# A change to a kernel

A Trainium2 kernel in raw Bass. Each change is traced through the code before it is run; then its result is given, and at the end why.

## The inputs

From the reference program:

~~~python
D_MODEL = 1024
BATCH = 1
SEQ = 1024
DEPTH = 1
MEM_LEN = 256
EXPAND = 2
D_MIX = EXPAND * D_MODEL
GLA_HEADS = 4
GLA_HEAD_K = 128
GLA_HEAD_V = 256
GLA_KEY_WIDTH = GLA_HEADS * GLA_HEAD_K
GLA_VAL_WIDTH = GLA_HEADS * GLA_HEAD_V
GLA_LOWRANK = 16
GLA_GATE_TAU = 16.0
HGRN_HEADS = 4
HGRN_HEAD_DIM = 128
HGRN_WIDTH = HGRN_HEADS * HGRN_HEAD_DIM
LB_FLOOR = 1e-30
XATTN_HEADS = 4
XATTN_HEAD_DIM = 128
XATTN_WIDTH = XATTN_HEADS * XATTN_HEAD_DIM
SPLIT_SIZES = (GLA_KEY_WIDTH, GLA_KEY_WIDTH, GLA_VAL_WIDTH, GLA_LOWRANK,
               HGRN_WIDTH, HGRN_WIDTH, HGRN_WIDTH,
               XATTN_WIDTH,
               D_MIX)
D_IN_PROJ = 6160
CHUNK = 16
NORM_EPS = 1e-6
PLE_DIM = 256
CHUNK_2 = 128
A_GROUPS = 8
A_GROUP_DIM = D_MODEL // A_GROUPS
A_WIDTH = A_GROUPS * A_GROUP_DIM
B_HEADS = 8
B_QK_DIM = 64
B_V_DIM = 2 * B_QK_DIM
B_QK_WIDTH = B_HEADS * 2 * B_QK_DIM
B_WIDTH = B_HEADS * B_V_DIM
Q_BLOCK = 128
ROPE_THETA = 10000.0
LN_EPS = 1e-5
RMS_EPS = 1e-5
def setup_inputs(seed=0):
    out = dict(first_inputs(seed))
    for name, value in second_inputs(seed + 1).items():
        if name != "x":
            out[name + "_2"] = value
    return out
def setup_inputs(seed=0):
    import zlib
    import numpy as np
    out = dict(_drawn_inputs(seed))
    spreads = {}
    factors = {'gla_b_gate': 3.449,
     'a_ln_g_2': 35.718,
     'a_ln_b_2': 64.0,
     'a_b_s_2': 8.0,
     'b_lam_q1_2': 3.693,
     'b_lam_k1_2': 8.0,
     'b_lam_q2_2': 64.0,
     'b_lam_k2_2': 64.0,
     'b_subln_g_2': 8.0}
    for name, (base, spread) in spreads.items():
        noise = np.random.default_rng([zlib.crc32(name.encode()), seed]).standard_normal(out[name].shape)
        drawn = base * np.exp(spread * noise) if base else spread * noise
        out[name] = __import__('jax').numpy.asarray(drawn.astype(out[name].dtype))
    for name, factor in factors.items():
        out[name] = (out[name] * factor).astype(out[name].dtype)
    return out
~~~

## The kernel

This version passes the check below. Parts that the changes do not touch are left out, as marked.

~~~python
from contextlib import ExitStack
import concourse.bass as bass
import concourse.mybir as mybir
import numpy as np
F32 = mybir.dt.float32
F32R = mybir.dt.float32r
I32 = mybir.dt.int32
ACT = mybir.ActivationFunctionType
ALU = mybir.AluOpType
AX = mybir.AxisListType
P = 128
TOK = 1024
D = 1024
KT = D // P
NT = TOK // P
HALF = 512
CB = 256
SLOTS = 4
MEM = 256
MT = MEM // P
# ... lines 21 to 24 left out
HEADS = 4
LEVELS = 7
CH = HALF // P
# ... lines 28 to 40 left out
Q1, K1, HQ, HF, XQ, GATE = 0, 512, 1024, 1536, 2048, 2560
# ... lines 42 to 45 left out
NORM, MEMN, GLAB, HLB, GLAN, HGN, XAN, SUBG, E1, E2, ROOT = 0, 8, 16, 20, 24, 26, 27, 28, 29, 30, 31
def build(nc, I, out):
    def dram(name, shape):
        return nc.dram_tensor(name, shape, F32, kind="Internal").ap()
    feat1 = dram("feat1", [ROWS1, TOK])
# ... lines 51 to 55 left out
    mixT = dram("mixT", [2 * D, TOK])
# ... lines 57 to 59 left out
    ybT = dram("ybT", [D, TOK])
    prodB = dram("prodB", [D, TOK])
    ctx = ExitStack()
    with ctx:
        def sb(name, shape, dt=F32, where=ctx):
            return where.enter_context(nc.sbuf_tensor(name, shape, dt))
        def sem(name):
            return ctx.enter_context(nc.semaphore(name))
        ident = sb("ident", [P, P])
        causal = sb("causal", [P, P])
        cols = sb("cols", [P, 32])
        lbc = sb("lbc", [P, 8, HEADS])
        lst = sb("lst", [P, NT, 16])
        small = sb("small", [P, 64])
        at_hi = sb("at_hi", [P, KT, TOK], F32R)
        at_lo = sb("at_lo", [P, KT, TOK], F32R)
# ... lines 76 to 80 left out
            x0 = sb("x0", [P, NT, D], F32, own)
# ... lines 82 to 95 left out
        with ExitStack() as own:
# ... lines 97 to 106 left out
            rkT = sb("rec_kT", [P, 2, P], F32, own)
# ... lines 108 to 123 stand in the diff
                fill = sb("fill", [P, 2, TOK], F32, part)
# ... lines 125 to 130 stand in the diff
                peg = sb("ple_gate", [P, 2, HALF], F32, part)
                mpb = sb("merge_b", [P, 2, HALF], F32, part)
# ... lines 133 to 167 left out
        ps_gemm = [bank(0)[:, 0, :], bank(1)[:, 0, :]]
        ps_a = bank(2, 2)
        ps_b = bank(4, 2)
        ps_6, ps_7 = bank(6)[:, 0, :], bank(7)[:, 0, :]
        ps_fill = [ps_a[:, 0, :], ps_a[:, 1, :], ps_b[:, 0, :], ps_b[:, 1, :]]
        credits = {}
        def credited(name, engine, credit):
            s = sem(name)
            credits.setdefault(engine, []).append((s, credit))
            return s
# ... lines 178 to 183 left out
        tile_done = credited("tile_done", "pe", 8)
        tile_out = credited("tile_out", "act", 2)
# ... lines 186 to 188 left out
        fill_tp = sem("fill_tp")
# ... lines 190 to 195 stand in the diff
            ins.then_inc(step, 1)
            dve.wait_ge(step, dve_steps[0])
        def phase_end(eng, n):
            eng.drain().then_inc(phase, 1)
            eng.wait_ge(phase, 5 * n)
        def root(pool, to, of, eps, sem_, between):
            shape = list(of.shape)
            pool.tensor_tensor(to, of, cols[:, eps:eps + 1].broadcast_to(shape), ALU.add).then_inc(sem_, 1)
            pool.wait_ge(sem_, between)
            pool.tensor_tensor(to, to, cols[:, ROOT:ROOT + 1].broadcast_to(shape), ALU.pow).then_inc(sem_, 1)
        class Segment:
            g, u = 0, 0
            def __init__(self, n, form, func, dest, at, scale=1.0):
                self.n, self.form, self.func, self.dest, self.at, self.scale = n, form, func, dest, at, scale
                self.place(Segment.g, Segment.u, 2, 0)
                Segment.g += n
                Segment.u += n if func is not None else 0
                self.u_end = Segment.u
            def place(self, g, u, stride, it0):
                self.first, self.stride = g, stride
                self.g0, self.u0, self.at0 = g - it0 * stride, u - it0 * stride, self.at - it0 * 2 * CB
        def alternate(segs, it0):
            g, u = segs[0].first, segs[0].u0
            for n, s in enumerate(segs):
                s.place(g + 2 * n, u + 2 * n, 2 * len(segs), it0)
            return segs
        Segment.g = Segment.u = 0
        gemm1 = [
# ... lines 224 to 226 left out
            Segment(2, "F", ACT.Copy, feat1, HQ),
            Segment(6, "T", ACT.Copy, tok1, 0),
# ... lines 229 to 235 stand in the diff
        ]
        def load_pair(sp, pair):
            for b in range(2):
                row = sp.snap(pair * (2 * P) + b * P)
                sp.wait_ge(w_split, pair * 2 + (b + 1))
                sp.dma_start(w_raw[:, b, :, :].rearrange("p k n -> p (k n)"),
                             I["weights"][bass.ds(row, P), :]).then_inc(w_loaded[b], 16)
        def gemm_sp(sp, segs):
            with sp.Fori(segs[0].first // 2 + 1, min((segs[-1].first + segs[-1].n) // 2 + 1, TOTAL_BLOCKS // 2)) as pair:
                load_pair(sp, pair)
# ... lines 246 to 249 left out
        def low_of(pool, segs):
            with pool.Fori(segs[0].first // 2 + 1, min((segs[-1].first + segs[-1].n) // 2 + 1, TOTAL_BLOCKS // 2)) as it:
                for b in range(2):
                    split_low(pool, it, b)
# ... lines 254 to 257 left out
        PARTS = 4
# ... lines 259 to 283 left out
        def gemm_pe(pe, segs):
            for s in segs:
                with pe.Fori(0, s.n // 2) as it:
                    for b in range(2):
                        for i in range(4):
                            for part in range(PARTS):
                                gemm_part(pe, s, it, b, i, part)
# ... lines 291 to 305 left out
        def gemm_act(act, segs):
            for s in segs:
                with act.Fori(0, s.n // 2) as it:
                    for b in range(2):
                        if s.func is not None:
                            for i in range(4):
                                evacuate(act, s, it, b, i)
                        if s is not gemm_last[-1]:
# ... lines 314 to 320 stand in the diff
                for n in range(self.cuts[slot], self.cuts[slot + 1]):
                    pair, b, i, part = n // (8 * PARTS), n // (4 * PARTS) % 2, n // PARTS % 4, n % PARTS
                    gemm_part(pe, self.segs[pair], it, b, i, part)
            def tiles(self, slot):
                return range(self.cuts[slot] // PARTS, self.cuts[slot + 1] // PARTS)
# ... lines 326 to 334 stand in the diff
                        split_low(pool, it * len(self.segs) + (self.segs[0].g0 // 2 + n // 8 + 1), n // 4 % 2)
# ... lines 336 to 341 stand in the diff
            Beside(2, 4, [Segment(4, "F", ACT.Copy, feat2, ZA), Segment(4, "T", ACT.Copy, tok2, PG)], SLOT_SHARES),
            Beside(4, 8, [Segment(8, "F", ACT.Copy, feat2, GA)], SLOT_SHARES),
        )
        gemm_b = [Segment(4, "F", ACT.Copy, prodB, 0)]
        beside_mixing = Beside(0, NT // 4, gemm_b, [1] * 4)
# ... lines 347 to 368 stand in the diff
            sem(n) for n in ("scaled", "mem_tp", "mem_ev", "mem_prod", "mem_out"))
        def p0_sp(sp):
            sp.dma_start(mem_in[:], I["mem"].rearrange("(t p) d -> p t d", p=P)).then_inc(mem_ld, 16)
            for to, of in ((ident, "ident"), (cols, "cols"), (causal, "causal")):
                sp.dma_start(to[:], I[of]).then_inc(consts_in, 16)
# ... lines 374 to 381 stand in the diff
                sp.wait_ge(mem_prod, 2 * n + 2)
                sp.dma_start(w_mem[:, n, :, :].rearrange("p k n -> p (k n)"),
                             I["w_mem"][(n + 2) * P:(n + 3) * P, :]).then_inc(memw_ld[n], 16)
# ... lines 385 to 387 left out
            sp.wait_ge(mem_st, 32)
# ... lines 389 to 395 stand in the diff
                                     scale=D ** -0.5, accum_out=small[:, t:t + 1]).then_inc(ss_done, 1)
            act.wait_ge(consts_in, 48)
            for k in range(KT):
                act.wait_ge(mem_tp, k + 1)
                nc.scalar.activation(mem_t[:, k, :], ps_fill[k % 4][:, 0:MEM], ACT.Copy,
                                     scale=cols[:, MEMN + k:MEMN + k + 1]).then_inc(mem_ev, 1)
            for n in range(2 * KT):
                act.wait_ge(fill_tp, n + 1)
                nc.scalar.activation(at_hi[:, n % KT, n // KT * HALF:(n // KT + 1) * HALF], ps_fill[n % 4], ACT.Copy,
                                     scale=cols[:, NORM + n % KT:NORM + n % KT + 1]).then_inc(fill_hi, 1)
# ... lines 406 to 631 left out
        r_on = credited("r_on", "act", 1)
# ... lines 633 to 638 stand in the diff
        gla = Mixer(2, 1.0 / TAU, feat1[Q1:, :], feat1[K1:, :], 0)
        hgrn = Mixer(1, 1.0, feat1[HQ - HEADS * P:, :], hgk, HEADS * P)
# ... lines 641 to 670 left out
        def p2_sp(sp):
            load_gates(sp, 0, 0)
            sp.dma_start(reset[:], I["reset"].partition_broadcast(P)).then_inc(r_const, 16)
            load_qk(sp, 0, gla, 0)
            load_gates(sp, 0, 1)
            sp.dma_start(lmask[:].rearrange("p l n -> p (l n)"), I["lmask"]).then_inc(r_const, 16)
# ... lines 677 to 680 left out
# ... lines 681 to 686 stand in the diff
                sp.wait_ge(r_Z, head * 8 + 4)
                sp.wait_ge(r_sc, head * 8 + 4)
# ... lines 689 to 694 stand in the diff
            load_gate(sp, head, mixer, 1)
            store_mixed(sp, head, mixer, 0)
            if after:
# ... lines 698 to 701 left out
                load_values(sp, head + 1, after, 1)
            sp.wait_ge(r_mx, head * 8 + (8 + 1))
# ... lines 704 to 709 stand in the diff
        def unit_tokens(u):
            return slice(u * UNIT, (u + 1) * UNIT)
# ... lines 712 to 776 left out
        def head_dve_rec(dve, head, mixer, after):
            w = mixer.nv * P
            for c in range(NT):
# ... lines 780 to 785 left out
                if c < NT - 1:
                    dve.wait_ge(r_kv, head * 7 + (c + 2))
                    dve.wait_ge(r_o, head * 8 + (c + 1 + 8))
                    if c == 0:
                        nc.vector.tensor_copy(rS[:, 0:w], ps_6[:, 0:w]).then_inc(r_S, 1)
                    else:
                        nc.vector.scalar_tensor_tensor(rS[:, 0:w], rS[:, 0:w], rdec[:, c:c + 1], ps_6[:, 0:w],
# ... lines 793 to 798 stand in the diff
# ... lines 799 to 803 left out
            nc.vector.tensor_reduce(rsc[:, c % 2, :], rM[:].rearrange("p l n -> p n l"), AX.X, ALU.add).then_inc(r_R, 1)
# ... lines 805 to 820 left out
        def head_act_rec(act, head, mixer, after):
            w = mixer.nv * P
            for c in range(NT):
# ... lines 824 to 830 left out
                nc.scalar.activation(rjunk[:, 0:w], ps_b[:, 1, 0:w], ACT.Square, scale=w ** -0.5,
                                     accum_out=small[:, c:c + 1]).then_inc(r_ss, 1)
                act.wait_ge(r_rs, head * 16 + (2 * c + 2))
# ... lines 834 to 839 stand in the diff
            nc.scalar.activation(rkT[:, c % 2, :], ps_b[:, 0, 0:P], ACT.Copy).then_inc(r_kTe, 1)
# ... lines 841 to 843 left out
        def head_pe_rec(pe, head, mixer, after):
            w = mixer.nv * P
            for c in range(NT):
                u, tok = c // 2, slice(c % 2 * P, (c % 2 + 1) * P)
# ... lines 848 to 872 left out
        def rec_products(pe, head, c):
            u, tok = c // 2, slice(c % 2 * P, (c % 2 + 1) * P)
# ... lines 875 to 881 left out
            nc.tensor.matmul(ps_a[:, 1, 3 * P:4 * P], rk[:, here], rq[:, here], start=True, stop=True).then_inc(r_sc, 1)
# ... lines 883 to 990 stand in the diff
                    sp.wait_ge(fill_lo, before + k - 1)
                sp.dma_start(fill[:, k % 2, :], src[k * P:(k + 1) * P, :]).then_inc(fill_in[k % 2], 16)
        def fill_high(act, loads):
            for k in range(KT):
                act.wait_ge(fill_in[k % 2], 16 * ((loads + k) // 2 + 1))
                nc.scalar.activation(at_hi[:, k, :], fill[:, k % 2, :], ACT.Copy).then_inc(fill_hi, 1)
        def fill_low(dve, before):
            for k in range(KT):
                dve.wait_ge(fill_hi, before + k + 1)
# ... lines 1000 to 1024 stand in the diff
                                     accum_out=small[:, t:t + 1]).then_inc(n_ss, 1)
            for n in range(2 * KT):
# ... lines 1027 to 1057 stand in the diff
        d_const, d_in, d_in_v = sem("d_const"), sem("d_in"), sem("d_in_v")
# ... lines 1059 to 1077 left out
        DSCALE = DK ** -0.5
# ... lines 1079 to 1114 left out
        def p8_pool(pool):
            pool.wait_ge(d_taba, 3)
            rope(pool, dk, dtk, d_rk, 0)
            for gemm in beside_attention:
                with pool.Fori(gemm.h0, min(gemm.h1, B_HEADS - 1)) as it:
                    head_pool(pool, gemm, it, False)
            head_pool(pool, gemm, B_HEADS - 1, True)
# ... lines 1122 to 1312 left out
        def p7_sp(sp):
            for to, of in ((sws[:].rearrange("p g n -> p (g n)"), I["ws"]), (swm[:], I["wmask"]),
                           (sbs[:].rearrange("p g n -> p (g n)"), I["bs"].partition_broadcast(P)),
# ... lines 1316 to 1322 stand in the diff
                    row = sp.snap(it * (4 * P) + j * P)
                    sp.wait_ge(s_p, n + 1)
                    sp.wait_ge(s_y, n + 1)
                    sp.dma_start(sv[:, j % 2, :], tok2[bass.ds(row, P), VA:VA + D]).then_inc(s_in_v[j % 2], 16)
                    for to, at in ((su, UA), (sz, ZA)):
                        sp.dma_start(to[:, j % 2], feat2[at:at + D, bass.ds(row, P)].rearrange("(g p) n -> p g n", p=P)
                                     ).then_inc(s_in_u[j % 2], 16)
# ... lines 1330 to 1336 stand in the diff
                    act.wait_ge(s_in_u[j % 2], it * 64 + 32 * (j // 2 + 1))
# ... lines 1338 to 1346 left out
        def p7_pool(pool):
            with pool.Fori(0, LOOP) as it:
                for j in range(4):
                    pool.wait_ge(s_st1, it * 16 + (4 * j + 2))
                    root(pool, small[:, 2:3], small[:, 1:2], E2, s_rs, it * 8 + (2 * j + 1))
                    beside_mixing.lows(pool, it, j)
# ... lines 1353 to 1386 left out
        def p7_pe(pe):
            pe.wait_ge(fill_lo, FILLED3 + KT)
            pe.wait_ge(s_ws, 1)
            with pe.Fori(0, LOOP) as it:
                for j in range(4):
                    beside_mixing.products(pe, it, j)
                    pe.wait_ge(s_vn, it * 8 + (2 * j + 1))
                    pe.wait_ge(s_y, it * 4 + (j + 2))
                    for g in range(8):
                        last = nc.tensor.matmul(ps_a[:, g // 4, (g % 4) * P:(g % 4 + 1) * P], sv[:, j % 2, g * P:(g + 1) * P],
                                                sws[:, g, :], start=True, stop=True)
                    last.then_inc(s_p, 1)
# ... lines 1399 to 1469 left out
        def p9_dve(dve):
            s = gemm_a[0]
            with dve.Fori(0, 2) as it:
                for n in range(8):
# ... lines 1474 to 1483 left out
                    dve.wait_ge(tile_out, it * 8 + (4 * s.g0 + n + 3))
                    nc.vector.tensor_tensor(to, a, b, ALU.add).then_inc(m_out, 1)
                    dve.wait_ge(m_sum, it * 16 + (2 * n + 2))
                    x = X[:, n, bass.ds(it * HALF, HALF)]
                    nc.vector.scalar_tensor_tensor(x, x, ALPHA, e, ALU.mult, ALU.add).then_inc(e_out, 1)
# ... lines 1489 to 1503 stand in the diff
                        for t in (2 * (n - 5), 2 * (n - 5) + 1):
# ... lines 1505 to 1535 left out
        def _(sp):
# ... lines 1537 to 1540 left out
            phase_end(sp, 2)
# ... lines 1542 to 1559 stand in the diff
            give_credits(pool, "pool")
# ... lines 1561 to 1563 left out
            phase_end(pool, 2)
# ... lines 1565 to 1582 stand in the diff
            give_credits(act, "act")
# ... lines 1584 to 1586 left out
            phase_end(act, 2)
# ... lines 1588 to 1602 stand in the diff
            give_credits(dve, "dve")
# ... lines 1604 to 1607 left out
# ... lines 1608 to 1621 stand in the diff
# ... lines 1622 to 1626 left out
# ... lines 1627 to 1641 stand in the diff
# ... lines 1642 to 1657 left out
    weights = np.concatenate([blocks(w) for w in (
        main[:, 2560:3072], main[:, 0:1024], main[:, 2048:2560],
        main[:, 1024:2048], main[:, 3072:],
        a["w_out"][0][:D], a["w_out"][0][D:],
        w2[:, 3072:7168],
        w2[:, 1024:1536], w2[:, 0:512], w2[:, 1536:2048], w2[:, 512:1024],
# ... lines 1664 to 1690 left out
    feed, I = {}, {}
# ... lines 1692 to 1694 left out
        I[name] = nc.dram_tensor(f"in_{name}", v.shape, mybir.dt.from_np(v.dtype), kind="ExternalInput").ap()
# ... lines 1696 to 1699 left out
~~~

## The check

Each version is built for the chip and then run in the instruction-level simulator with its race detector on. The run must end, and the outputs must be finite and agree with the reference within bounds. A version can fail by a data race, a semaphore race, a deadlock, NaN or inf, wrong values, a read of memory that it has not written, or a refusal by the build. The simulator fills memory that was never written with NaN and refuses most reads of bytes that still belong to an earlier tile. The race detector takes semaphore waits and drains, with what follows from them, as order. Queue order serves between TensorE's matmuls and transposes, except in the row-tile case below; on another engine it does not order a compute instruction's write after an earlier compute instruction's read, whatever the distance. It also counts as data races, when nothing orders them, two engines on one PSUM bank and 32-partition quadrant, reads included; two matmuls from different row tiles of one tiling mode into one bank and quadrant; and two Pool instructions in which different Q7 cores both read or both write the same 16 partitions, the cores being counted from each operand's start partition. A wait on an engine's compute instruction covers its earlier compute instructions. Most reads of SBUF or PSUM bytes last written under another tensor's name are refused, padding included.

## Change 1, to the kernel above

~~~diff
--- before.py
+++ after.py
@@ -108,16 +108,7 @@
             ron = sb("rec_on", [P, 2, 2 * P], F32, own)
             rjunk = sb("rec_junk", [P, 2 * P], F32, own)
             rmx = sb("rec_mx", [P, 2, HALF], F32, own)
-        with ExitStack() as own:
-            cmk = sb("ca_mk", [P, HEADS, MEM], F32, own)
-            cmv = sb("ca_mv", [P, MT, HEADS * P], F32, own)
-            cq = sb("ca_q", [P, TOK], F32, own)
-            cg = sb("ca_gate", [P, TOK], F32, own)
-            cp = sb("ca_p", [P, CH, MEM], F32, own)
-            cpT = sb("ca_pT", [P, CH, MT, P], F32, own)
-            con = sb("ca_on", [P, CH, P], F32, own)
-            cjunk = sb("ca_junk", [P, CH, P], F32, own)
-            cmx = sb("ca_mx", [P, TOK], F32, own)
+            rfill = sb("rec_fill", [P, TOK], F32, own)
         with ExitStack() as own:
             X = sb("X", [P, NT, D], F32, own)
             with ExitStack() as part:
@@ -125,6 +116,17 @@
                 bc = sb("bc", [P, 2, D], F32, part)
                 xj = sb("xj", [P, D], F32, part)
                 branch = sb("branch", [P, KT, TOK], F32, part)
+            with ExitStack() as part:
+                sb("place_of_fill3", [P, 2, TOK], F32, part)
+                cmk = sb("ca_mk", [P, HEADS, MEM], F32, part)
+                cmv = sb("ca_mv", [P, MT, HEADS * P], F32, part)
+                cq = sb("ca_q", [P, 2, TOK], F32, part)
+                cg = sb("ca_gate", [P, 2, TOK], F32, part)
+                cp = sb("ca_p", [P, CH, MEM], F32, part)
+                cpT = sb("ca_pT", [P, CH, MT, P], F32, part)
+                con = sb("ca_on", [P, CH, P], F32, part)
+                cjunk = sb("ca_junk", [P, CH, P], F32, part)
+                cmx = sb("ca_mx", [P, 2, TOK], F32, part)
             with ExitStack() as part:
                 pT = sb("pT", [P, 2, TOK], F32, part)
                 wple = sb("wple", [P, 2, HALF], F32, part)
@@ -190,6 +192,7 @@
         fill_hi = sem("fill_hi")
         fill_lo = sem("fill_lo")
         step = sem("step")
+        FILLED0, FILLED1, FILLED2, FILLED3 = 2 * KT, 3 * KT, 4 * KT, 6 * KT
         dve_steps = [0]
         def link(dve, ins):
             dve_steps[0] += 1
@@ -229,7 +232,7 @@
             Segment(2, "F", ACT.Copy, feat1, XQ),
             Segment(8, "F", ACT.Silu, feat1, GATE),
         ]
-        gemm_out = [[Segment(4, "T", None, None, 0)] for h in range(2)]
+        gemm_out = [[Segment(4, "T", None, None, 0)], [Segment(2, "T", None, None, c) for c in (0, 2 * CB)]]
         gemm2 = [
             Segment(12, "T", ACT.Copy, tok2, QH),
             Segment(4, "F", ACT.Silu, feat2, ZB),
@@ -314,7 +317,7 @@
                             split_high(act, s, it, b)
         class Beside:
             def __init__(self, h0, h1, segs, shares):
-                self.h0, self.h1, self.segs = h0, h1, alternate(segs, h0)
+                self.h0, self.h1, self.segs = h0, h1, alternate(segs, h0) if len(segs) > 1 or h0 else segs
                 self.parts = len(segs) * 8 * PARTS
                 self.cuts = [round(self.parts * sum(shares[:n]) / sum(shares)) for n in range(len(shares) + 1)]
             def products(self, pe, it, slot):
@@ -326,9 +329,13 @@
             def results(self, act, it, slot):
                 for n in self.tiles(slot):
                     s, b, i = self.segs[n // 8], n // 4 % 2, n % 4
-                    evacuate(act, s, it, b, i)
+                    if s.func is not None:
+                        evacuate(act, s, it, b, i)
                     if i == 3:
                         split_high(act, s, it, b)
+            def sums(self, dve, it, slot):
+                for n in self.tiles(slot):
+                    sum_tile(dve, self.segs[n // 8], it, n // 4 % 2, n % 4)
             def lows(self, pool, it, slot):
                 for n in self.tiles(slot):
                     if n % 4 == 3:
@@ -336,6 +343,7 @@
             def weights(self, sp, it):
                 for n in range(len(self.segs)):
                     load_pair(sp, it * len(self.segs) + (self.segs[0].g0 // 2 + n + 1))
+        beside_cross = Beside(0, HEADS // 2, gemm_out[0], [3, 2, 3] * 4)
         SLOT_SHARES = [6] + sum([[1.5 + 0.25 * qb, 1.5] for qb in range(NT)], []) + [3]
         beside_attention = (
             Beside(0, 2, [Segment(4, "T", ACT.Copy, tok2, VA), Segment(4, "F", ACT.Copy, feat2, UA)], SLOT_SHARES),
@@ -347,22 +355,23 @@
         gemm_a = [Segment(4, "F", None, None, 0)]
         gemm_last = [Segment(2, "T", None, None, c) for c in (0, 2 * CB)]
         assert Segment.g == TOTAL_BLOCKS
+        def sum_tile(dve, s, it, b, i):
+            dve.wait_ge(tile_done, it * 8 + (4 * (s.g0 + b) + i + 9))
+            x = X[:, 2 * i:2 * i + 2, bass.ds(it * (2 * CB) + (s.at0 + b * CB), CB)]
+            nc.vector.tensor_tensor(x, ps_gemm[i % 2].rearrange("p (t n) -> p t n", t=2), x, ALU.add).then_inc(tile_out, 1)
         def gemm_dve_add(dve, segs):
             for s in segs:
                 with dve.Fori(0, s.n // 2) as it:
                     for b in range(2):
                         for i in range(4):
-                            dve.wait_ge(tile_done, it * 8 + (4 * (s.g0 + b) + i + 9))
-                            x = X[:, 2 * i:2 * i + 2, bass.ds(it * (2 * CB) + (s.at0 + b * CB), CB)]
-                            nc.vector.tensor_tensor(x, ps_gemm[i % 2].rearrange("p (t n) -> p t n", t=2), x,
-                                                    ALU.add).then_inc(tile_out, 1)
+                            sum_tile(dve, s, it, b, i)
         def all_stored(eng, segs):
             for n in range(SLOTS):
                 eng.wait_ge(stored[n], 16 * (segs[-1].u_end + 1))
         def all_products(eng, segs):
             eng.wait_ge(tile_done, 4 * (segs[-1].first + segs[-1].n) + 8)
         consts_in, mem_ld, ss_done, rs_done = (sem(n) for n in ("consts_in", "mem_ld", "ss_done", "rs_done"))
-        x_ld = [sem(f"x_ld{t}") for t in range(NT)]
+        x_ld = [sem(f"x_ld{t}") for t in range(NT // 2)]
         memw_ld = [sem("memw_ld0"), sem("memw_ld1")]
         mem_st = sem("mem_st")
         scaled, mem_tp, mem_ev, mem_prod, mem_out = (
@@ -374,8 +383,9 @@
             for n in range(2):
                 sp.dma_start(w_mem[:, n, :, :].rearrange("p k n -> p (k n)"),
                              I["w_mem"][n * P:(n + 1) * P, :]).then_inc(memw_ld[n], 16)
-            for t in range(NT):
-                sp.dma_start(x0[:, t, :], I["x"][t * P:(t + 1) * P, :]).then_inc(x_ld[t], 16)
+            for t in range(0, NT, 2):
+                sp.dma_start(x0[:, t:t + 2, :], I["x"][t * P:(t + 2) * P, :].rearrange("(t p) d -> p t d", p=P)
+                             ).then_inc(x_ld[t // 2], 16)
             with sp.Fori(0, 1) as pair:
                 load_pair(sp, pair)
             for n in range(2):
@@ -389,7 +399,7 @@
         def p0_act(act):
             junk = stage[:].rearrange("p (a b) n -> p a (b n)", a=2)
             for t in range(MT + NT):
-                act.wait_ge(mem_ld if t < MT else x_ld[t - MT], 16)
+                act.wait_ge(mem_ld if t < MT else x_ld[(t - MT) // 2], 16)
                 if t >= 2:
                     act.wait_ge(ss_done, t - 1)
                 nc.scalar.activation(junk[:, t % 2], mem_in[:, t, :] if t < MT else x0[:, t - MT, :], ACT.Square,
@@ -633,6 +643,7 @@
         r_F = credited("r_F", "pe", 2)
         r_mx = credited("r_mx", "dve", 1)
         r_st = credited("r_st", "sp", 16)
+        r_fill = sem("r_fill")
         class Mixer:
             def __init__(self, nv, scale, q, k, at):
                 self.nv, self.scale, self.q, self.k, self.at = nv, scale, q, k, at
@@ -681,6 +692,8 @@
             every_head(sp, head_sp)
             sp.wait_ge(r_st, 16 * (2 * 2 * HEADS + 1))
         def head_sp(sp, head, mixer, after):
+            if mixer is hgrn:
+                fill_gla(sp, head, 0)
             if after:
                 sp.wait_ge(r_E, head * 16 + 8)
                 load_gates(sp, head + 1, 0)
@@ -689,6 +702,9 @@
                 load_qk(sp, head + 1, after, 0)
                 sp.wait_ge(r_E, head * 16 + 16)
                 load_gates(sp, head + 1, 1)
+            if mixer is hgrn:
+                fill_gla(sp, head, 1)
+            if after:
                 sp.wait_ge(r_o, head * 8 + (4 + 8))
                 load_values(sp, head + 1, after, 0)
             sp.wait_ge(r_mx, head * 8 + (4 + 1))
@@ -704,6 +720,25 @@
             if after:
                 load_gate(sp, head + 1, after, 0)
             store_mixed(sp, head, mixer, 1)
+        FILL_OF = FILLED0 - 2 * HEADS
+        def fill_part(eng, head, p):
+            k = 2 * head - 2 * HEADS + p if isinstance(head, int) else eng.snap(head * 2 - 2 * HEADS + p)
+            return bass.ds(k, 1)
+        def fill_gla(sp, head, p):
+            row = 2 * (head - HEADS) * P + p * P if isinstance(head, int) else sp.snap(head * (2 * P) - 2 * HEADS * P + p * P)
+            sp.wait_ge(r_st, 16 * (2 * HEADS + 1))
+            sp.wait_ge(fill_lo, head * 2 + (FILL_OF + p))
+            sp.dma_start(rfill[:], mixT[bass.ds(row, P), :]).then_inc(r_fill, 16)
+        def fill_gla_high(act, head, p):
+            act.wait_ge(r_fill, head * 32 + (16 * p + 16 - 32 * HEADS))
+            nc.scalar.activation(at_hi[:, fill_part(act, head, p), :].rearrange("p o n -> p (o n)"), rfill[:],
+                                 ACT.Copy).then_inc(fill_hi, 1)
+        def fill_gla_low(dve, head, p):
+            k = fill_part(dve, head, p)
+            dve.wait_ge(fill_hi, head * 2 + (FILL_OF + p + 1))
+            nc.vector.tensor_tensor(at_lo[:, k, :].rearrange("p o n -> p (o n)"), rfill[:],
+                                    at_hi[:, k, :].rearrange("p o n -> p (o n)").bitcast(F32),
+                                    ALU.subtract).then_inc(fill_lo, 1)
         def block_halves(ap, s):
             v = ap.rearrange("p (n a s) -> p n a s", a=2, s=s)
             return v[:, :, 0, :], v[:, :, 1, :]
@@ -793,6 +828,8 @@
                                                        ALU.mult, ALU.add).then_inc(r_S, 1)
                 if c:
                     gated(dve, head, mixer, c - 1)
+                if mixer is hgrn and c in (3, 7):
+                    fill_gla_low(dve, head, c // 4)
             gated(dve, head, mixer, NT - 1)
         def rec_scores(dve, head, c):
             dve.wait_ge(r_sc, head * 8 + (c + 1))
@@ -834,6 +871,8 @@
                 act.wait_ge(r_F, head * 8 + (c + 1))
                 nc.scalar.activation(ron[:, c % 2, 0:w], ps_b[:, 1, 0:w], ACT.Copy,
                                      scale=small[:, 8 + c:9 + c]).then_inc(r_on, 1)
+                if mixer is hgrn and c in (2, 6):
+                    fill_gla_high(act, head, c // 4)
         def rec_keys(act, head, c):
             act.wait_ge(r_kt, head * 7 + (c + 1))
             act.wait_ge(r_kv, head * 7 + (max(c - 1, 0) + 1))
@@ -883,108 +922,134 @@
             if c < NT - 1:
                 pe.wait_ge(r_kTe, head * 7 + (c + 1))
                 nc.tensor.transpose(ps_b[:, 0, 0:P], rZ[:, u, KS, tok], ident[:]).then_inc(r_kt, 1)
-        c_in, c_nm, c_r, c_t, c_te, c_o, c_ss, c_f, c_F = (
-            sem(n) for n in ("c_in", "c_nm", "c_r", "c_t", "c_te", "c_o", "c_ss", "c_f", "c_F"))
-        c_s, c_rs, c_mem = sem("c_s"), sem("c_rs"), sem("c_mem")
+        c_in, c_mem = [sem("c_in0"), sem("c_in1")], sem("c_mem")
+        c_nm, c_r, c_t, c_te, c_o, c_ss, c_f, c_F = (
+            sem(n) for n in ("c_nm", "c_r", "c_t", "c_te", "c_o", "c_ss", "c_f", "c_F"))
+        c_s, c_rs = sem("c_s"), sem("c_rs")
         c_e = credited("c_e", "act", 4)
         c_on = credited("c_on", "dve", 1)
-        c_mx = credited("c_mx", "dve", 1)
-        c_st = credited("c_st", "sp", 16)
+        c_mx = credited("c_mx", "dve", 4)
+        c_st = credited("c_st", "act", 32)
+        x_in, bc_in, x2_st = sem("x_in"), sem("bc_in"), sem("x2_st")
         C_AT = GATE + 3 * 512
         XSCALE = P ** -0.5
+        PAIRS = HEADS // 2
+        def halves():
+            return [(j, hf, 2 * j + hf) for j in range(2) for hf in range(2)]
         def p3_sp(sp):
             sp.dma_start(cmk[:].rearrange("p h m -> p (h m)"), mk_dram).then_inc(c_mem, 16)
             sp.dma_start(cmv[:].rearrange("p t n -> p (t n)"), mv_dram).then_inc(c_mem, 16)
-            with sp.Fori(0, HEADS) as it:
-                row = sp.snap(it * P)
-                sp.wait_ge(c_mx, it * 2 + 1)
-                sp.dma_start(cq[:], feat1[XQ:XQ + 512, :][bass.ds(row, P), :]).then_inc(c_in, 16)
-                sp.dma_start(cg[:], feat1[C_AT:C_AT + 512, :][bass.ds(row, P), :]).then_inc(c_in, 16)
-                sp.wait_ge(c_mx, it * 2 + 3)
-                sp.dma_start(mixT[3 * 512:4 * 512, :][bass.ds(row, P), :], cmx[:]).then_inc(c_st, 16)
-            sp.wait_ge(c_st, 16 * (HEADS + 1))
+            with sp.Fori(0, PAIRS) as it:
+                for j in range(2):
+                    row = sp.snap(it * (2 * P) + j * P)
+                    sp.wait_ge(c_mx, it * 4 + (2 * j + 2))
+                    sp.dma_start(cq[:, j, :], feat1[XQ:XQ + 512, :][bass.ds(row, P), :]).then_inc(c_in[j], 16)
+                    sp.dma_start(cg[:, j, :], feat1[C_AT:C_AT + 512, :][bass.ds(row, P), :]).then_inc(c_in[j], 16)
+                    if j == 0:
+                        t = slice(0, NT)
+                        sp.dma_start(X[:, :, bass.ds(sp.snap(it * HALF), HALF)],
+                                     I["x"].rearrange("(t p) d -> p t d", p=P)[:, :, bass.ds(sp.snap(it * HALF), HALF)]
+                                     ).then_inc(x_in, 16)
+                beside_cross.weights(sp, it)
         def p3_pe(pe):
             pe.wait_ge(c_mem, 32)
-            with pe.Fori(0, HEADS) as it:
-                pe.wait_ge(c_in, it * 32 + 32)
-                for hf in range(2):
-                    pe.wait_ge(c_e, it * 8 + (4 * hf + 4))
-                    for j in range(CH):
-                        t = CH * hf + j
-                        last = nc.tensor.matmul(ps_a[:, j // 2, (j % 2) * MEM:(j % 2 + 1) * MEM], cq[:, t * P:(t + 1) * P],
-                                                cmk[:, bass.ds(it, 1), :].rearrange("p o m -> p (o m)"),
+            pe.wait_ge(fill_lo, FILLED1)
+            with pe.Fori(0, PAIRS) as it:
+                for j, hf, n in halves():
+                    head = pe.snap(it * 2 + j)
+                    col = pe.snap(it * (2 * P) + j * P)
+                    if hf == 0:
+                        pe.wait_ge(c_in[j], it * 32 + 32)
+                    pe.wait_ge(c_e, it * 16 + (4 * n + 4))
+                    for b in range(CH):
+                        t = CH * hf + b
+                        last = nc.tensor.matmul(ps_a[:, b // 2, (b % 2) * MEM:(b % 2 + 1) * MEM], cq[:, j, t * P:(t + 1) * P],
+                                                cmk[:, bass.ds(head, 1), :].rearrange("p o m -> p (o m)"),
                                                 start=True, stop=True)
                     last.then_inc(c_s, 1)
-                    pe.wait_ge(c_e, it * 8 + (4 * hf + 8))
-                    if True:
-                        pe.wait_ge(c_on, it * 2 + (hf + 1))
-                    for j in range(CH):
+                    beside_cross.products(pe, it, 3 * n)
+                    pe.wait_ge(c_e, it * 16 + (4 * n + 8))
+                    pe.wait_ge(c_on, it * 4 + (n + 1))
+                    for b in range(CH):
                         for m in range(MT):
-                            n = MT * j + m
-                            last = nc.tensor.transpose(ps_b[:, n // 4, (n % 4) * P:(n % 4 + 1) * P],
-                                                       cp[:, j, m * P:(m + 1) * P], ident[:])
+                            i = MT * b + m
+                            last = nc.tensor.transpose(ps_b[:, i // 4, (i % 4) * P:(i % 4 + 1) * P],
+                                                       cp[:, b, m * P:(m + 1) * P], ident[:])
                     last.then_inc(c_t, 1)
-                    pe.wait_ge(c_te, it * 2 + (hf + 1))
-                    for j in range(CH):
+                    beside_cross.products(pe, it, 3 * n + 1)
+                    pe.wait_ge(c_te, it * 4 + (n + 1))
+                    for b in range(CH):
                         for m in range(MT):
-                            last = nc.tensor.matmul(ps_6[:, j * P:(j + 1) * P], cpT[:, j, m, :],
-                                                    cmv[:, m, bass.ds(it * P, P)], start=(m == 0), stop=(m == MT - 1))
+                            last = nc.tensor.matmul(ps_6[:, b * P:(b + 1) * P], cpT[:, b, m, :],
+                                                    cmv[:, m, bass.ds(col, P)], start=(m == 0), stop=(m == MT - 1))
                     last.then_inc(c_o, 1)
-                    pe.wait_ge(c_on, it * 2 + (hf + 2))
-                    pe.wait_ge(c_mx, it * 2 + (hf + 1))
-                    for j in range(CH):
-                        last = nc.tensor.transpose(ps_7[:, j * P:(j + 1) * P], con[:, j, :], ident[:])
+                    beside_cross.products(pe, it, 3 * n + 2)
+                    pe.wait_ge(c_on, it * 4 + (n + 2))
+                    pe.wait_ge(c_mx, it * 4 + (n + 4))
+                    for b in range(CH):
+                        last = nc.tensor.transpose(ps_7[:, b * P:(b + 1) * P], con[:, b, :], ident[:])
                     last.then_inc(c_F, 1)
         def p3_act(act):
-            with act.Fori(0, HEADS) as it:
-                for hf in range(2):
-                    act.wait_ge(c_nm, it * 2 + (hf + 1))
-                    for j in range(CH):
-                        nc.scalar.activation(cp[:, j, :], ps_a[:, j // 2, (j % 2) * MEM:(j % 2 + 1) * MEM], ACT.Exp,
-                                             bias=small[:, 4 + j:5 + j], scale=XSCALE,
-                                             accum_out=small[:, 8 + j:9 + j]).then_inc(c_e, 1)
-                    act.wait_ge(c_t, it * 2 + (hf + 1))
+            with act.Fori(0, PAIRS) as it:
+                for j, hf, n in halves():
+                    act.wait_ge(c_nm, it * 4 + (n + 1))
+                    for b in range(CH):
+                        nc.scalar.activation(cp[:, b, :], ps_a[:, b // 2, (b % 2) * MEM:(b % 2 + 1) * MEM], ACT.Exp,
+                                             bias=small[:, 4 + b:5 + b], scale=XSCALE,
+                                             accum_out=small[:, 8 + b:9 + b]).then_inc(c_e, 1)
+                    beside_cross.results(act, it, 3 * n)
+                    act.wait_ge(c_t, it * 4 + (n + 1))
                     nc.scalar.activation(cpT[:].rearrange("p j m n -> p (j m n)"), ps_b[:].rearrange("p a n -> p (a n)"),
                                          ACT.Copy).then_inc(c_te, 1)
-                    act.wait_ge(c_o, it * 2 + (hf + 1))
-                    act.wait_ge(c_r, it * 2 + (hf + 1))
-                    for j in range(CH):
-                        nc.scalar.activation(cjunk[:, j, :], ps_6[:, j * P:(j + 1) * P], ACT.Square,
-                                             scale=small[:, 16 + j:17 + j], accum_out=small[:, 20 + j:21 + j]).then_inc(c_ss, 1)
+                    beside_cross.results(act, it, 3 * n + 1)
+                    act.wait_ge(c_o, it * 4 + (n + 1))
+                    act.wait_ge(c_r, it * 4 + (n + 1))
+                    for b in range(CH):
+                        nc.scalar.activation(cjunk[:, b, :], ps_6[:, b * P:(b + 1) * P], ACT.Square,
+                                             scale=small[:, 16 + b:17 + b], accum_out=small[:, 20 + b:21 + b]).then_inc(c_ss, 1)
+                    beside_cross.results(act, it, 3 * n + 2)
+                    if hf == 1:
+                        act.wait_ge(c_mx, it * 4 + (n + 5))
+                        act.dma_start(mixT[3 * 512:4 * 512, :][bass.ds(it * (2 * P) + j * P, P), :], cmx[:, j, :]).then_inc(c_st, 16)
+            act.wait_ge(c_st, 16 * (HEADS + 2))
         def p3_pool(pool):
-            with pool.Fori(0, HEADS) as it:
-                for hf in range(2):
-                    pool.wait_ge(c_ss, it * 8 + (4 * hf + 4))
-                    root(pool, small[:, 24:28], small[:, 20:24], E1, c_rs, it * 4 + (2 * hf + 1))
+            with pool.Fori(0, PAIRS) as it:
+                for j, hf, n in halves():
+                    for i in range(2):
+                        beside_cross.lows(pool, it, 3 * n + i)
+                    pool.wait_ge(c_ss, it * 16 + (4 * n + 4))
+                    root(pool, small[:, 24:28], small[:, 20:24], E1, c_rs, it * 8 + (2 * n + 1))
+                    beside_cross.lows(pool, it, 3 * n + 2)
         def p3_dve(dve):
-            with dve.Fori(0, HEADS) as it:
-                for hf in range(2):
-                    n = lambda per: it * (2 * per) + hf * per
-                    dve.wait_ge(c_s, it * 2 + (hf + 1))
+            with dve.Fori(0, PAIRS) as it:
+                for j, hf, n in halves():
+                    dve.wait_ge(c_s, it * 4 + (n + 1))
                     nc.vector.reduce_max(small[:, 0:4], ps_a[:].rearrange("p a (j m) -> p (a j) m", m=MEM),
                                          AX.X).then_inc(c_f, 1)
-                    dve.wait_ge(c_f, it * 6 + (3 * hf + 1))
+                    dve.wait_ge(c_f, it * 12 + (3 * n + 1))
                     nc.vector.tensor_scalar(small[:, 4:8], small[:, 0:4], -XSCALE, None, ALU.mult).then_inc(c_nm, 1)
-                    dve.wait_ge(c_e, it * 8 + (4 * hf + 8))
+                    if n == 0:
+                        dve.wait_ge(x_in, it * 16 + 16)
+                    beside_cross.sums(dve, it, 3 * n)
+                    dve.wait_ge(c_e, it * 16 + (4 * n + 8))
                     nc.vector.reciprocal(small[:, 12:16], small[:, 8:12]).then_inc(c_f, 1)
-                    dve.wait_ge(c_f, it * 6 + (3 * hf + 2))
+                    dve.wait_ge(c_f, it * 12 + (3 * n + 2))
                     nc.vector.tensor_scalar(small[:, 16:20], small[:, 12:16], P ** -0.5, None, ALU.mult).then_inc(c_r, 1)
-                    dve.wait_ge(c_rs, it * 4 + (2 * hf + 2))
+                    beside_cross.sums(dve, it, 3 * n + 1)
+                    dve.wait_ge(c_rs, it * 8 + (2 * n + 2))
                     nc.vector.tensor_tensor(small[:, 28:32], small[:, 24:28], small[:, 12:16], ALU.mult).then_inc(c_f, 1)
-                    dve.wait_ge(c_f, it * 6 + (3 * hf + 3))
+                    dve.wait_ge(c_f, it * 12 + (3 * n + 3))
                     nc.vector.tensor_tensor(con[:], ps_6.rearrange("p (j n) -> p j n", n=P),
                                             small[:, 28:32].rearrange("p (j o) -> p j o", o=1).broadcast_to([P, CH, P]),
                                             ALU.mult).then_inc(c_on, 1)
+                    beside_cross.sums(dve, it, 3 * n + 2)
                     if hf == 0:
-                        dve.wait_ge(c_st, it * 16 + 16)
-                    dve.wait_ge(c_F, it * 2 + (hf + 1))
+                        dve.wait_ge(c_st, it * 32 + (16 * j + 16))
+                    dve.wait_ge(c_F, it * 4 + (n + 1))
                     tok = slice(hf * HALF, (hf + 1) * HALF)
-                    nc.vector.scalar_tensor_tensor(cmx[:, tok], ps_7, cols[:, XAN:XAN + 1], cg[:, tok], ALU.mult,
+                    nc.vector.scalar_tensor_tensor(cmx[:, j, tok], ps_7, cols[:, XAN:XAN + 1], cg[:, j, tok], ALU.mult,
                                                    ALU.mult).then_inc(c_mx, 1)
-        x_in, bc_in, x2_st = sem("x_in"), sem("bc_in"), sem("x2_st")
         n_ss, n_rs, n_scaled = sem("n_ss"), sem("n_rs"), sem("n_scaled")
-        FILLED0, FILLED1, FILLED2 = 2 * KT, 3 * KT, 4 * KT
-        FILLED3 = 6 * KT
         def fill_load(sp, src, before, loads):
             for k in range(KT):
                 if k >= 2:
@@ -1000,25 +1065,20 @@
                 nc.vector.tensor_tensor(at_lo[:, k, :], fill[:, k % 2, :], at_hi[:, k, :].bitcast(F32),
                                         ALU.subtract).then_inc(fill_lo, 1)
         def p4_sp(sp):
-            sp.dma_start(X[:], I["x"].rearrange("(t p) d -> p t d", p=P)).then_inc(x_in, 16)
+            sp.wait_ge(c_st, 16 * (HEADS + 2))
+            fill_load(sp, mixT[D:2 * D, :], FILLED1, 0)
             sp.dma_start(bc[:, 0, :], I["final_norm"].partition_broadcast(P)).then_inc(bc_in, 16)
-            fill_load(sp, mixT[0:D, :], FILLED0, 0)
-            gemm_sp(sp, gemm_out[0])
-            all_products(sp, gemm_out[0])
-            fill_load(sp, mixT[D:2 * D, :], FILLED1, KT)
             gemm_sp(sp, gemm_out[1])
             for t in range(NT):
                 sp.wait_ge(n_scaled, t + 1)
                 sp.dma_start(x2_dram[t * P:(t + 1) * P, :], X[:, t, :]).then_inc(x2_st, 16)
             sp.wait_ge(x2_st, 16 * NT)
         def p4_act(act):
+            all_products(act, gemm_out[0])
             fill_high(act, 0)
-            gemm_act(act, gemm_out[0])
-            all_products(act, gemm_out[0])
-            fill_high(act, KT)
             gemm_act(act, gemm_out[1])
-            act.wait_ge(tile_out, 4 * (gemm_out[1][0].first + 4) + 2)
             for t in range(NT):
+                act.wait_ge(tile_out, 4 * (gemm_out[1][1].first + 1) + t // 2 + 3)
                 if t:
                     act.wait_ge(n_ss, t)
                 nc.scalar.activation(xj[:], X[:, t, :], ACT.Square, scale=D ** -0.5,
@@ -1027,31 +1087,41 @@
                 act.wait_ge(fill_tp, 2 * KT + n + 1)
                 nc.scalar.activation(at_hi[:, n % KT, n // KT * HALF:(n // KT + 1) * HALF], ps_fill[n % 4],
                                      ACT.Copy).then_inc(fill_hi, 1)
+        def last_sum(dve, s, n):
+            dve.wait_ge(tile_done, 4 * s.first + n + 9)
+            c = slice(s.at + n // 4 * CB, s.at + (n // 4 + 1) * CB)
+            x = X[:, 2 * (n % 4):2 * (n % 4) + 2, c]
+            nc.vector.tensor_tensor(x, ps_gemm[n % 2].rearrange("p (t n) -> p t n", t=2), x, ALU.add).then_inc(tile_out, 1)
         def p4_dve(dve):
-            fill_low(dve, FILLED0)
-            dve.wait_ge(x_in, 16)
-            gemm_dve_add(dve, gemm_out[0])
             all_products(dve, gemm_out[0])
             fill_low(dve, FILLED1)
-            gemm_dve_add(dve, gemm_out[1])
+            gemm_dve_add(dve, gemm_out[1][:1])
             dve.wait_ge(bc_in, 16)
-            for t in range(NT):
-                dve.wait_ge(n_rs, 2 * t + 2)
-                rs = small[:, 16 + t:17 + t]
-                nc.vector.scalar_tensor_tensor(X[:, t, :], X[:, t, :], rs, bc[:, 0, :], ALU.mult,
-                                               ALU.mult).then_inc(n_scaled, 1)
+            for n in range(8):
+                last_sum(dve, gemm_out[1][1], n)
+                if n > 4:
+                    residual_norm(dve, 2 * (n - 5))
+            residual_norm(dve, NT - 2)
             for n in range(2 * KT):
                 k, h = n % KT, n // KT
                 dve.wait_ge(fill_hi, FILLED2 + n + 1)
                 part = slice(h * HALF, (h + 1) * HALF)
                 nc.vector.tensor_tensor(at_lo[:, k, part], ps_fill[n % 4], at_hi[:, k, part].bitcast(F32),
                                         ALU.subtract).then_inc(fill_lo, 1)
+        def residual_norm(dve, t0):
+            for t in (t0, t0 + 1):
+                dve.wait_ge(n_rs, 2 * t + 2)
+                nc.vector.scalar_tensor_tensor(X[:, t, :], X[:, t, :], small[:, 16 + t:17 + t], bc[:, 0, :], ALU.mult,
+                                               ALU.mult).then_inc(n_scaled, 1)
         def p4_pe(pe):
-            pe.wait_ge(fill_lo, FILLED1)
-            gemm_pe(pe, gemm_out[0])
             pe.wait_ge(fill_lo, FILLED2)
             gemm_pe(pe, gemm_out[1])
             fill_transposes(pe, X, FILLED2, n_scaled, 0)
+        def p4_pool(pool):
+            low_of(pool, gemm_out[1])
+            for t in range(NT):
+                pool.wait_ge(n_ss, t + 1)
+                root(pool, small[:, 16 + t:17 + t], small[:, t:t + 1], E1, n_rs, 2 * t + 1)
         def p5_pe(pe):
             pe.wait_ge(fill_lo, FILLED3)
             gemm_pe(pe, gemm2)
@@ -1316,7 +1386,7 @@
                            (sgb[:, 0, :], I["a_ln_g"].partition_broadcast(P)),
                            (sgb[:, 1, :], I["a_ln_b"].partition_broadcast(P))):
                 sp.dma_start(to, of).then_inc(s_const, 16)
-            fill_load(sp, ybT, FILLED3, 2 * KT)
+            fill_load(sp, ybT, FILLED3, KT)
             with sp.Fori(0, LOOP) as it:
                 for j in range(4):
                     n = it * 4 + j
@@ -1330,7 +1400,7 @@
                     if j == 1:
                         beside_mixing.weights(sp, it)
         def p7_act(act):
-            fill_high(act, 2 * KT)
+            fill_high(act, KT)
             with act.Fori(0, LOOP) as it:
                 for j in range(4):
                     v, u, z = sv[:, j % 2, :], su[:, j % 2], sz[:, j % 2]
@@ -1489,15 +1559,10 @@
             branch_low(dve, FILLED3 + 2 * KT)
             dve.wait_ge(e_out, 2 * NT + 2)
             gemm_dve_add(dve, gemm_last[:1])
-            s = gemm_last[1]
             for n in range(8):
-                t0 = 4 * s.first + n
-                dve.wait_ge(tile_done, t0 + 9)
-                c = slice(s.at + n // 4 * CB, s.at + (n // 4 + 1) * CB)
-                x = X[:, 2 * (n % 4):2 * (n % 4) + 2, c]
-                nc.vector.tensor_tensor(x, ps_gemm[n % 2].rearrange("p (t n) -> p t n", t=2), x, ALU.add).then_inc(tile_out, 1)
+                last_sum(dve, gemm_last[1], n)
                 if n >= 4:
-                    dve.wait_ge(tile_out, t0 + 3)
+                    dve.wait_ge(tile_out, 4 * gemm_last[1].first + n + 3)
                     for t in (2 * (n - 4), 2 * (n - 4) + 1):
                         last_norm(dve, t)
                     if n >= 5:
@@ -1542,18 +1607,17 @@
             p2_sp(sp)
             phase_end(sp, 3)
             p3_sp(sp)
+            p4_sp(sp)
             phase_end(sp, 4)
-            p4_sp(sp)
-            phase_end(sp, 5)
             gemm_sp(sp, gemm2)
             all_stored(sp, gemm2)
-            phase_end(sp, 6)
+            phase_end(sp, 5)
             p8_sp(sp)
             all_stored(sp, beside_attention[-1].segs)
-            phase_end(sp, 7)
+            phase_end(sp, 6)
             p7_sp(sp)
             all_stored(sp, gemm_b)
-            phase_end(sp, 8)
+            phase_end(sp, 7)
             p9_sp(sp)
         @block.gpsimd
         def _(pool):
@@ -1565,18 +1629,14 @@
             p2_pool(pool)
             phase_end(pool, 3)
             p3_pool(pool)
+            p4_pool(pool)
             phase_end(pool, 4)
-            low_of(pool, gemm_out[0] + gemm_out[1])
-            for t in range(NT):
-                pool.wait_ge(n_ss, t + 1)
-                root(pool, small[:, 16 + t:17 + t], small[:, t:t + 1], E1, n_rs, 2 * t + 1)
+            low_of(pool, gemm2)
             phase_end(pool, 5)
-            low_of(pool, gemm2)
+            p8_pool(pool)
             phase_end(pool, 6)
-            p8_pool(pool)
+            p7_pool(pool)
             phase_end(pool, 7)
-            p7_pool(pool)
-            phase_end(pool, 8)
             p9_pool(pool)
         @block.scalar
         def _(act):
@@ -1588,15 +1648,14 @@
             p2_act(act)
             phase_end(act, 3)
             p3_act(act)
+            p4_act(act)
             phase_end(act, 4)
-            p4_act(act)
+            gemm_act(act, gemm2)
             phase_end(act, 5)
-            gemm_act(act, gemm2)
+            p8_act(act)
             phase_end(act, 6)
-            p8_act(act)
+            p7_act(act)
             phase_end(act, 7)
-            p7_act(act)
-            phase_end(act, 8)
             p9_act(act)
         @block.vector
         def _(dve):
@@ -1608,14 +1667,13 @@
             p2_dve(dve)
             phase_end(dve, 3)
             p3_dve(dve)
+            p4_dve(dve)
             phase_end(dve, 4)
-            p4_dve(dve)
             phase_end(dve, 5)
+            p8_dve(dve)
             phase_end(dve, 6)
-            p8_dve(dve)
+            p7_dve(dve)
             phase_end(dve, 7)
-            p7_dve(dve)
-            phase_end(dve, 8)
             p9_dve(dve)
         @block.tensor
         def _(pe):
@@ -1627,15 +1685,14 @@
             p2_pe(pe)
             phase_end(pe, 3)
             p3_pe(pe)
+            p4_pe(pe)
             phase_end(pe, 4)
-            p4_pe(pe)
+            p5_pe(pe)
             phase_end(pe, 5)
-            p5_pe(pe)
+            p8_pe(pe)
             phase_end(pe, 6)
-            p8_pe(pe)
+            p7_pe(pe)
             phase_end(pe, 7)
-            p7_pe(pe)
-            phase_end(pe, 8)
             p9_pe(pe)
 def blocks(w, width=CB):
     k, n = w.shape
~~~

### Trace

1. Hunks in order.
   - `rec_fill` joins the recurrence buffers, and the cross buffers move into a part beside `X`, with `cq`, `cg` and `cmx` doubled.
   - `FILLED0..3` move up. `gemm_out[1]` splits in two. `Beside` gains `sums`, a `func is not None` test and a condition on `alternate`.
   - `beside_cross` is new. `sum_tile` is factored out. `x_ld` becomes four semaphores, one per two tiles.
   - `r_fill` and the `fill_gla*` helpers fill `at_hi`/`at_lo` from `mixT[0:D]` during the hgrn heads.
   - p3 is rewritten over `PAIRS = 2` trips of four halves, with `c_in[2]`, `c_mx` credit 4 and `c_st` credit 32. Stores move to the activation queue.
   - p4 loses its first fill and gemm, gains `last_sum`, `residual_norm` and `p4_pool`, and joins p3 in one phase.
   - Phases are renumbered, and `fill_load`/`fill_high` in p7 count `KT` loads.

2. Space and aliasing. The new part holds 8 + 4 + 4 + 8 + 8 + 4 + 4 + 2 + 2 + 8 = 52 KiB. The first part holds 8 + 8 + 4 + 32 = 52 KiB, so nothing grows there. `fill` in p4 sits at `place_of_fill3`, which p3 never touches. `bc` covers `cmk` and `cmv`. It is loaded after `fill_load`, whose last wait is fill_lo >= FILLED1 + 6, an increment DVE gives after its final `c_F`, so PE is past both tensors. `xj` covers `cq[:, 0]` and is written after the `tile_out` waits. These close.

3. `X` halves. Trip 0 loads columns 0 to 511 and trip 1 loads 512 to 1023. `gemm_out[0]` trip `it` sums blocks at `it * 512 + b * 256`. DVE waits `x_in` >= 16, then 32. The second load is issued after `c_mx` >= 6, two completed halves, so DVE already passed its wait for 16. Closed.

4. Slots of `beside_cross`. The 32 parts cut at 0, 3, 5, 8, 11, 13, 16, 19, 21, 24, 27, 29, 32. Tiles fall in slots 1, 2, 4, 5, 7, 8, 10, 11. Can PE and DVE block each other? Tile 2 begins in slot 3 and needs tile 0 summed. DVE sums it in slot 1, before `c_rs`. Tile 1 is summed after `con`, before the `c_F` wait, while PE's `c_F` work needs only `c_on` and the previous `c_mx`. `split_high` and `split_low` both fall in slots 5 and 11. In trip 1 the weights come after `c_mx` >= 8, all of trip 0. No cycle is visible; the bodies of `gemm_part` and `split_high` are left out.

5. hgrn fill. `FILL_OF = 8`. Head 4, p 0 waits fill_lo >= 16, its value already; head 7, p 1 waits 23. DVE subtracts only after `fill_hi`, so a reload of the single `rfill` follows both readers. `r_st` >= 144 is one credit plus all eight gla stores, and no hgrn store is out at the first such wait. The second load of a head needs DVE's c = 3, which needs nothing SP issues after it in the printed lines. Closed.

6. PSUM and small columns in p3. Scores wait c_e = 16·it + 4·n + 4, so the previous half's four exponentials have read `ps_a`. `ps_7` waits c_mx = 4·it + n + 4, credit 4 plus all earlier halves. `con` is rewritten after `c_F`. `small[:, 12:16]` is rewritten after the `c_f` wait that covers its readers. Closed.

7. The stores of `cmx`. The writing side is `act.dma_start(... cmx[:, j, :]).then_inc(c_st, 16)` at hf 1, once for each j. The guard is `dve.wait_ge(c_st, it * 32 + (16 * j + 16))` at hf 0.
   - Trip 0: thresholds 16 and 32, both met by the credit of 32.
   - Trip 1, j 0: threshold 48, meant to be the credit plus the store of trip 0, j 0.
   - Trip 1, j 1: threshold 64, meant to be the credit plus both trip 0 stores.
   - End: 16·(4 + 2) = 96, every store.

8. Can a different increment reach 48? Before this wait DVE has passed `c_e` of trip 1, half 0. ACT issues trip 0's j 1 store before those exponentials, so both stores have been started when DVE waits. Does anything order the first store's completion before the second? ACT waits only `c_mx` (7 and then 8 after the credit: 4·0 + 1 + 5 = 6 for n = 1 and 8 for n = 3); the figure 7 is wrong and 6 and 8 stand. Neither concerns `c_st`. DVE in trip 0, j 1 asks 32, which the credit meets without any store. So both stores may be in flight on one semaphore.

9. Does the shared queue help? The Trainium skill's DMA page states that completion is not FIFO for one issuing engine, and that two DMAs in flight on one semaphore can satisfy a threshold with mixed increments, advising one semaphore per in-flight slot. So 48 can be met by parts of both stores while `cmx[:, 0, :]` is still being read. The old `c_st` had credit 16 and demanded every earlier store, so no second store could be outstanding.

10. The same question at 64. Trip 1's j 0 store is issued after half 1, before DVE reaches the wait of half 2, if ACT has got that far; DVE's `c_e` wait of half 2 lies behind that issue. Its 16 can stand in for trip 0's j 1 store, though by then only if an earlier store lags. The same ambiguity holds. By contrast `c_in[j]` is split by j and each wait takes both of its loads.

11. p4 tail. ACT waits tile_out = 4·(first + 1) + t//2 + 3, credit 2 plus tile 4 + t//2 inclusive, before it squares `X[:, t, :]`. DVE scales rows 0 and 1 only after tile 5, while tile 4 had finished them. The `n_rs` waits are 2t + 2. `c_st` >= 96 orders the read of `mixT[D:2 * D]` after all stores. With the phase end gone, `all_products` keeps the refill of `at_hi` and `at_lo` behind the products of `gemm_out[0]`. Closed.

12. Weighing. The slots, fill and aliasing close. The `c_st` wait of 48 has two unordered stores able to meet it, independent of schedule as far as ordering goes. The overwrite of `cmx[:, 0]` is then unordered too, but the wait with ambiguous increments is met first. The forecast is a semaphore race on `c_st`.

Verdict before the run: it fails with a semaphore race (chance of passing: 14 in 100).

### Result

The version failed with a semaphore race.

~~~text
SemaphoreRace: DVE (I-7031) waits for semaphore $190 c_st >= 48, which can be met by Activation (I-3964) (incremented it to 48) and also by Activation (I-4011) (incremented it to 64): on hardware the wait may pass after either.
~~~

## Trying a fix

Steps 7 to 9 found it. DVE's `c_st >= 48` is the trip 1, j 0 wait over a credit of 32; Activation I-3964 and I-4011, reaching 48 and 64, are trip 0's two stores, both possibly in flight. Each j needs its own count, which also mends the wait for 64 (step 10).

~~~diff
--- before.py
+++ after.py
@@ -930,5 +930,5 @@
         c_on = credited("c_on", "dve", 1)
         c_mx = credited("c_mx", "dve", 4)
-        c_st = credited("c_st", "act", 32)
+        c_st = [credited(f"c_st{j}", "act", 16) for j in range(2)]
         x_in, bc_in, x2_st = sem("x_in"), sem("bc_in"), sem("x2_st")
         C_AT = GATE + 3 * 512
@@ -1011,6 +1011,7 @@
                     if hf == 1:
                         act.wait_ge(c_mx, it * 4 + (n + 5))
-                        act.dma_start(mixT[3 * 512:4 * 512, :][bass.ds(it * (2 * P) + j * P, P), :], cmx[:, j, :]).then_inc(c_st, 16)
-            act.wait_ge(c_st, 16 * (HEADS + 2))
+                        act.dma_start(mixT[3 * 512:4 * 512, :][bass.ds(it * (2 * P) + j * P, P), :], cmx[:, j, :]).then_inc(c_st[j], 16)
+            for j in range(2):
+                act.wait_ge(c_st[j], 16 * (PAIRS + 1))
         def p3_pool(pool):
             with pool.Fori(0, PAIRS) as it:
@@ -1045,5 +1046,5 @@
                     beside_cross.sums(dve, it, 3 * n + 2)
                     if hf == 0:
-                        dve.wait_ge(c_st, it * 32 + (16 * j + 16))
+                        dve.wait_ge(c_st[j], it * 16 + 16)
                     dve.wait_ge(c_F, it * 4 + (n + 1))
                     tok = slice(hf * HALF, (hf + 1) * HALF)
@@ -1066,5 +1067,6 @@
                                         ALU.subtract).then_inc(fill_lo, 1)
         def p4_sp(sp):
-            sp.wait_ge(c_st, 16 * (HEADS + 2))
+            for j in range(2):
+                sp.wait_ge(c_st[j], 16 * (PAIRS + 1))
             fill_load(sp, mixT[D:2 * D, :], FILLED1, 0)
             sp.dma_start(bc[:, 0, :], I["final_norm"].partition_broadcast(P)).then_inc(bc_in, 16)
~~~

DVE now asks `c_st[j]` for 16, the credit, then 32, which adds only trip 0's store of that j. Trip 1's store of that j follows `c_mx` increments behind the wait, so it cannot stand in. Each semaphore ends at 48, which ACT and SP both await. One semaphore is added while `x_ld` gave back four. The main risk is a later fault in the joined p3 and p4 that the first message hid; the printed counts show none. Chance of passing: 80 in 100.

The patched version passed the check.

The pass confirms that one count per slot ends the ambiguity in the waits of both `j`, with both end waits at 48; it was not run on a chip. The patch cures the fault, adds no more order than needed and gives up no overlap: the two stores may still be in flight together. The hunks were tested only together. The printed lines show no other place to mend.

## Why change 1 failed

The rule that decides stands on the Trainium skill's DMA page: completion is not FIFO per issuing engine, and DMAs in flight that share a semaphore can fill each other's count. Before the change, `dve.wait_ge(c_st, it * 16 + 16)` with a credit of 16 asked for every earlier store before `cmx` was rewritten, so no second store could be in flight.

A chip could be harmed too: DVE may overwrite `cmx[:, 0, :]` while its store still reads it, spoiling `mixT`. Not run.

The trace in hindsight. The forecast before the first run was right. Steps 7 to 9 decided it and hold: thresholds 48 and 64 against a credit of 32, two stores in flight, no FIFO completion. Step 8's "7 and then 8" is corrected there to 6 and 8; these thresholds include the credit of 4, so its words "after the credit" are wrong: 2 and 4 halves are asked beyond it. Step 10's second ambiguous wait, at 64, is real in the code but not in the message; the patched version lacks it, since each slot has its own semaphore. Step 4's slots and step 5's fill counts recount correctly, though both rested partly on left-out lines. The patched version keeps these parts, and its pass settles the doubts about them for the simulator only.

To carry over. When a single buffer becomes two slots and its DMA semaphore's credit grows to match, check that no wait for one slot's transfer can be met by the other's; a shared count cannot tell two DMAs in flight apart.
